# A change to a kernel

A Trainium2 kernel in Tile for eight cores. Each change is traced through the code before it is run; then its result is given, and at the end why.

## The inputs

From the reference program:

~~~python
D_MODEL = 1024
BATCH = 1
SEQ = 256
DEPTH = 2
GRID_W = 64
CTX_LEN = 256
D_FF = 2816
N_MOD = 9
N_BRANCH = 3
FOURIER_GROUPS = 4
FOURIER_CH = 64
RET_HEADS = 6
RET_QK = 32
RET_V = 64
RET_CHUNK = 128
DIFF_HEADS = 6
DIFF_QK = 32
DIFF_V = 64
Q_BLOCK = 128
ROPE_BASE = 10000.0
EPS = 1e-6
F_W = FOURIER_GROUPS * FOURIER_CH
RET_QW = RET_HEADS * RET_QK
RET_VW = RET_HEADS * RET_V
DIFF_QW = DIFF_HEADS * 2 * DIFF_QK
DIFF_VW = DIFF_HEADS * DIFF_V
D_IN = F_W + 2 * RET_QW + 2 * RET_VW + 2 * DIFF_QW + DIFF_VW + N_BRANCH * D_MODEL
kernel_name = "hybrid_fourier_retention_diffattn_dit"
_drawn_inputs = setup_float32
def setup_float32(seed: int = 0) -> dict:
    key = jax.random.key(0)
    ks = jax.random.split(key, 20)
    f32 = jnp.float32
    def nrm(k, shape, scale):
        return jax.random.normal(k, shape, f32) * scale
    base_logit = jnp.log(2.0 ** (5.0 + jnp.arange(RET_HEADS, dtype=f32)) - 1.0)
    return {
        "x": nrm(ks[0], (BATCH, SEQ, D_MODEL), 1.0),
        "c": nrm(ks[1], (BATCH, D_MODEL), 1.0),
        "ctx": nrm(ks[2], (BATCH, CTX_LEN, D_MODEL), 1.0),
        "c_ctx": nrm(ks[3], (D_MODEL,), 1.0),
        "w_ada": nrm(ks[4], (DEPTH, D_MODEL, N_MOD * D_MODEL), 0.5 * D_MODEL ** -0.5),
        "b_ada": nrm(ks[5], (DEPTH, N_MOD * D_MODEL), 0.02),
        "norm_g": 1.0 + nrm(ks[6], (DEPTH, 3, D_MODEL), 0.02),
        "ffn_w1": nrm(ks[7], (DEPTH, 2, D_MODEL, D_FF), D_MODEL ** -0.5),
        "ffn_w3": nrm(ks[8], (DEPTH, 2, D_MODEL, D_FF), D_MODEL ** -0.5),
        "ffn_w2": nrm(ks[9], (DEPTH, 2, D_FF, D_MODEL), D_FF ** -0.5),
        "w_in": nrm(ks[10], (DEPTH, D_MODEL, D_IN), D_MODEL ** -0.5),
        "ret_decay_logit": base_logit + nrm(ks[11], (DEPTH, 2, RET_HEADS), 0.01),
        "diff_lambda": nrm(ks[12], (DEPTH, 4, DIFF_QK), 0.1),
        "diff_subln": 1.0 + nrm(ks[13], (DEPTH, DIFF_V), 0.02),
        "w_branch_f": nrm(ks[14], (DEPTH, F_W, D_MODEL), F_W ** -0.5),
        "w_branch_r": nrm(ks[15], (DEPTH, RET_VW, D_MODEL), RET_VW ** -0.5),
        "w_branch_d": nrm(ks[16], (DEPTH, DIFF_VW, D_MODEL), DIFF_VW ** -0.5),
        "w_out": nrm(ks[17], (DEPTH, D_MODEL, D_MODEL), D_MODEL ** -0.5),
        "final_g": 1.0 + nrm(ks[18], (D_MODEL,), 0.02),
    }
def setup_float32(seed=0):
    import zlib
    import numpy as np
    out = dict(_drawn_inputs(seed))
    spreads = {}
    factors = {'norm_g': 5.538, 'diff_subln': 26.972, 'final_g': 8.547}
    for name, (base, spread) in spreads.items():
        noise = np.random.default_rng([zlib.crc32(name.encode()), seed]).standard_normal(out[name].shape)
        drawn = base * np.exp(spread * noise) if base else spread * noise
        out[name] = jnp.asarray(drawn.astype(out[name].dtype))
    for name, factor in factors.items():
        out[name] = (out[name] * factor).astype(out[name].dtype)
    return out
def setup_inputs():
    return {k: jnp.asarray(v).astype(jnp.bfloat16) for k, v in setup_float32(0).items()}
~~~

## The kernel

This version passes the check below. Parts that the changes do not touch are left out, as marked.

~~~python
import math
import numpy as np
import ml_dtypes
from concourse import mybir, bass
ALL = ("core_a", "core_b", "hbm")
D = 1024
# ... lines 7 to 14 stand in the diff
        "w_branch_f": (None, None, ALL),
        "w_branch_r": (None, None, ALL),
        "w_branch_d": (None, None, ALL),
        "w_out": (None, ALL, None),
    }
def _tables():
    L = 256
    order = np.array([32 * s + 16 * t + q for t in range(2) for s in range(8) for q in range(16)])
    pos = order.astype(np.float64)
    inv_r = 10000.0 ** (-np.arange(0, 32, 2) / 32.0)
    inv_a = 10000.0 ** (-np.arange(0, 16, 2) / 16.0)
    rows = (order // 64).astype(np.float64)
    cols = (order % 64).astype(np.float64)
# ... lines 28 to 40 left out
    big = np.concatenate([tabA, tabB, tabC, delta.reshape(128, 512)], 1).astype(np.float32)
    ang = 2 * np.pi * np.outer(order, order) / L
    cl = np.cos(ang) / 16.0
    sl = -np.sin(ang) / 16.0
    lt = np.stack([cl.reshape(2, 128, L), sl.reshape(2, 128, L)], 0)
    lt = lt.transpose(2, 0, 1, 3).reshape(128, 4 * L)
    angc = 2 * np.pi * np.outer(np.arange(64), np.arange(64)) / 64
    cc, sc = np.cos(angc) / 8.0, np.sin(angc) / 8.0
    cst = np.concatenate(
        [np.concatenate([cc[:, 32 * h:32 * h + 32], sc[:, 32 * h:32 * h + 32]], 1) for h in range(2)], 1
    )
    ident = np.eye(128)
    sel = np.tile(np.eye(16), (8, 1))
# ... lines 54 to 60 stand in the diff
    f16 = mybir.dt.float16
    f32 = mybir.dt.float32
    AF = mybir.ActivationFunctionType
    ALU = mybir.AluOpType
    AX = mybir.AxisListType
    G = [list(range(8))]
    V, S, T, P = nc.vector, nc.scalar, nc.tensor, nc.gpsimd
# ... lines 68 to 77 stand in the diff
    def wdma(out, in_):
        i = nc.sync.dma_start(out=out, in_=in_)
        ins_ = i.ins if hasattr(i, "ins") else i
        if len(chain) >= DEPTH:
            tc.add_manual_dep(ins_, chain[-DEPTH].name,
                              mybir.DependencyInfo(mybir.DependencyClass.Sync, mybir.DependencyReason.DATA),
                              reason="pace weight loads")
        chain.append(ins_)
        return i
    def nm(b):
        uid[0] += 1
        return f"{b}_{uid[0]}"
    with tc.sbuf_pool(name="const", bufs=1) as cp, tc.sbuf_pool(name="wts", bufs=1) as wp, \
            tc.sbuf_pool(name="act", bufs=2) as ap, tc.psum_pool(name="ps", bufs=8) as pp:
        def ps(dt=f32):
            return pp.tile([128, 512 if dt == f32 else 1024], dt, name=nm("ps"), tag="ps")
        def at(shape, dt, tag, bufs=2):
            return ap.tile(shape, dt, name=nm(tag), tag=tag, bufs=bufs)
# ... lines 96 to 116 stand in the diff
        ident = small[:, 0:128]
        blk = small[:, 128:256]
# ... lines 119 to 128 stand in the diff
            w = wp.tile([128, 8, n], bf, name=f"wada{l}_{p}", tag=f"wada{p}" if p in (0, 4) else "wadam", bufs=1 if p in (0, 4) else 2)
            src = ins["w_ada"][l].rearrange("(k p) f -> p k f", p=128)
            if p < 4:
                src = src[:, :, 2048 * p:2048 * (p + 1)][:, :, bass.ds(pid * 256, 256)]
            else:
# ... lines 134 to 153 stand in the diff
            W["ffn", l, f] = (w1, w3, w2)
        def load_mix(l):
            wm = wp.tile([128, 8, 640], bf, name=f"wm{l}", tag="wm", bufs=1)
            src = ins["w_in"][l].rearrange("(k p) f -> p k f", p=128)
            def seg(dst, base, n, total, idx):
                wdma(wm[:, :, dst:dst + n], src[:, :, base:base + total][:, :, bass.ds(idx * n, n)])
# ... lines 160 to 164 left out
            seg(448, 0, 64, 256, pid // 2)
# ... lines 166 to 171 left out
            for w0, n, rows, nme in ((8, 2, 128, "w_branch_f"), (0, 4, 96, "w_branch_r"), (4, 4, 96, "w_branch_d")):
                bsrc = ins[nme][l].rearrange("(r a c) n -> a r c n", a=n, c=16)
                for a in range(n):
                    wdma(wb[0:rows, w0 + a, :], bsrc[a])
            wo = wp.tile([128, D], bf, name=f"wo{l}", tag="wo", bufs=1)
            wdma(wo[:], ins["w_out"][l])
            W["mix", l] = (wm, wg, wb, wo)
        def prep_mix(l):
            wm = W["mix", l][0]
            for k in range(0, 8, 4):
                ks = slice(k, k + 4)
                for (s0, d0, grp, hw) in ((0, 128, 4, 16), (64, 192, 8, 8), (320, 256, 8, 8)):
                    a = wm[:, ks, s0:s0 + grp * hw].rearrange("p k (g h) -> p k g h", h=hw)
                    b = wm[:, ks, d0:d0 + grp * hw].rearrange("p k (g h) -> p k g h", h=hw)
# ... lines 186 to 193 stand in the diff
        tabA, tabB, tabC = big[:, 0:256], big[:, 256:512], big[:, 512:768]
        delta = big[:, 768:1280]
        cst = ct([128, 64], bf, "cst")
        wdma(cst[:], cst_d[:, bass.ds((pid % 2) * 64, 64)])
        wdma(small[:, 400:1424], small_d[:, 400:1424])
        lg_raw = ct([128, 4, 1], bf, "lg_raw")
        wdma(lg_raw[:], ins["ret_decay_logit"].rearrange("l d h -> (l d) h")[:, bass.ds(hd, 1)].partition_broadcast(128))
        lv = ct([128, 256], bf, "lv")
# ... lines 202 to 207 stand in the diff
        load_ffn(1, 0)
# ... lines 209 to 229 stand in the diff
                mods[l, s] = ct([128, 9, 8], f32, f"mods{l}{s}")
        def ada(l, plist):
            np_ = sum(2 if p < 4 else 1 for p in plist)
            pt = ps()
            i = 0
            for p in plist:
                for a in range(2 if p < 4 else 1):
                    for k in range(8):
                        T.matmul(pt[:, 4 * i:4 * i + 4], lhsT=wada[l, p][:, k, 128 * a:128 * a + 128],
                                 rhs=sc[:, k, :], start=(k == 0), stop=(k == 7))
                    i += 1
            mine = at([128, 2 * np_], f32, f"mmine{np_}", 1)
            pv4 = pt[:, 0:4 * np_].rearrange("p (i h s) -> p i h s", h=2, s=2)
            mv = mine[:].rearrange("p (i s) -> p i s", s=2)
            V.tensor_copy(mv, pv4[:, :, 0, :])
            V.tensor_tensor(out=mv, in0=mv, in1=pv4[:, :, 1, :], op=ALU.add)
            every = at([128, 8, 2 * np_], f32, f"mall{np_}", 1)
            with tc.collective(replica_groups=G, shared_outs=[every[:]], sems=1, stream="m") as cc:
                inc = cc.remote_dma_broadcast_einops(every[:], mine[:], remote_sem=cc.sems[0], repeat="R p f -> S p R f")
                cc.wait_inc(cc.sems[0], inc, acquire=[every[:]])
            ev = every[:].rearrange("p r (i s) -> p r i s", s=2)
            bias = bg if l == 0 else bg2
            i = 0
            for p in plist:
                for s in range(2):
                    if p < 4:
                        V.tensor_tensor(
                            out=mods[l, s][:, 2 * p:2 * p + 2, :].rearrange("p j k -> p (j k)").rearrange("p (r a) -> p r a", a=2),
                            in0=ev[:, :, i:i + 2, s],
                            in1=bias[:, 16 * p:16 * p + 16].rearrange("p (r a) -> p r a", a=2), op=ALU.add)
                    else:
                        V.tensor_tensor(out=mods[l, s][:, 8, :], in0=ev[:, :, i, s], in1=bias[:, 64:72], op=ALU.add)
                i += 2 if p < 4 else 1
        Acoef, Gcoef = {}, {}
        def derive_A(l, n):
            for s in range(2):
                a = ct([128, 8], f32, f"A{l}{n}{s}")
# ... lines 267 to 272 stand in the diff
                a = ct([128, 8], f32, f"G{l}{n}{s}")
# ... lines 274 to 287 stand in the diff
        def norm_stats(s, A):
# ... lines 289 to 308 stand in the diff
            w = 512 if hl else 256
            hb = at([128, 512], f16, f"hb{s}", 1)
            hv = hb[:, 0:256].rearrange("p (k t) -> p k t", k=8)
            if hl:
                V.tensor_tensor(out=xn[:], in0=xn[:], in1=bk(B), op=ALU.add)
                V.tensor_copy(hv, xn[:])
                V.tensor_tensor(out=hb[:, 256:512].rearrange("p (k t) -> p k t", k=8), in0=xn[:], in1=hv, op=ALU.subtract)
            else:
                V.tensor_tensor(out=hv, in0=xn[:], in1=bk(B), op=ALU.add)
            hg = at([128, 8, 512], f16, f"hg{s}", 1)
            hgw = hg[:].rearrange("p r w -> p (r w)")[:, 0:8 * w].rearrange("p (r w) -> p r w", r=8)
            with tc.collective(replica_groups=G, shared_outs=[hg[:]], sems=1, stream=STR[s]) as cc:
                inc = cc.remote_dma_broadcast_einops(hgw, hb[:, 0:w], remote_sem=cc.sems[0], repeat="R p f -> S p R f")
                cc.wait_inc(cc.sems[0], inc, acquire=[hg[:]])
            return hgw.rearrange("p r (k t q) -> p k t r q", t=2, q=16)
        def send_y(s, y, hl=False):
            w = 4096 if hl else 2048
            rv = at([128, 4096], f16, f"hg{s}", 1)
            with tc.collective(replica_groups=G, shared_outs=[rv[:]], sems=1, stream=STR[s]) as cc:
                inc = cc.remote_dma_broadcast_einops(
                    rv[:, 0:w], y[:, 0:w], remote_sem=cc.sems[0], rearrange="R (S q) f -> S (R q) f")
                cc.wait_inc(cc.sems[0], inc, acquire=[rv[:]])
            return rv, w
        def residual(s, rvw, l, n):
            rv, w = rvw
            pt = ps()
# ... lines 335 to 343 left out
        def down(s, gs, wsl, hl=False, mid=None):
            y = at([128, 4096], f16, f"y{s}", 1)
            n = len(gs)
            for t in range(2):
                if t == 1 and mid is not None:
                    mid()
                for h in range(2):
                    pt = ps()
# ... lines 352 to 362 left out
        def ffn_up(s, hg, l, f):
            w1, w3, w2 = W["ffn", l, f]
            hl = l == 0 and f == 0
            nk = 16 if hl else 8
            gs, idx = [], []
            for mi, (m0, mw) in enumerate(MT):
# ... lines 369 to 382 left out
                else:
                    V.scalar_tensor_tensor(out=g[0:mw, 0:256], in0=t[0:mw, :], scalar=1.0 / 32, in1=pa[0:mw, 256:512], op0=ALU.mult, op1=ALU.mult)
                    gs.append(g[0:mw, 0:256])
                    idx.append(mi)
            return gs, (lambda i: w2[0:MT[idx[i]][1], idx[i], :]), hl
        z = ct([128, 4], f32, "z")
        za = ct([128, 4], f32, "za")
        lg = ct([128, 4], f32, "lg")
        nlg = ct([128, 4], f32, "nlg")
        lg256 = ct([128, 4], f32, "lg256")
        lam_init = [0.8 - 0.6 * math.exp(-0.3 * l) for l in range(2)]
        lvp = ct([128, 4, 32], f32, "lvp")
        lsum = ct([128, 4], f32, "lsum")
# ... lines 396 to 401 stand in the diff
            S.activation(za[:], za[:], AF.Exp)
            S.activation(za[:], za[:], AF.Ln, bias=1.0)
            V.tensor_scalar(out=lg[:], in0=z[:], scalar1=0.0, scalar2=None, op0=ALU.min)
            V.tensor_tensor(out=lg[:], in0=lg[:], in1=za[:], op=ALU.subtract)
            V.tensor_scalar(out=nlg[:], in0=lg[:], scalar1=-1.0, scalar2=None, op0=ALU.mult)
            V.tensor_scalar(out=lg256[:], in0=lg[:], scalar1=256.0, scalar2=None, op0=ALU.mult)
            lv4 = lv[:].rearrange("p (a b d) -> p a b d", b=2, d=32)
            V.tensor_tensor(out=lvp[:], in0=lv4[:, :, 0, :], in1=lv4[:, :, 1, :], op=ALU.mult)
            V.reduce_sum(lsum[:], lvp[:], axis=AX.X)
            S.activation(lsum[:], lsum[:], AF.Exp)
            l2 = lsum[:].rearrange("p (l a) -> p l a", a=2)
            V.tensor_tensor(out=nlam[:], in0=l2[:, :, 1], in1=l2[:, :, 0], op=ALU.subtract)
# ... lines 414 to 417 left out
        def decay(l):
            f_, b_ = 2 * l, 2 * l + 1
            d = at([128, 4, 256], f32, "D", 1)
            t1 = at([128, 512], f32, "ropeA", 1)
            dx = d[:, 2:4, :].rearrange("p a b -> p (a b)")
            dc = d[:, 0:2, :].rearrange("p a b -> p (a b)")
            V.tensor_scalar(out=t1[:], in0=delta, scalar1=lg[:, f_:f_ + 1], scalar2=None, op0=ALU.mult)
            V.scalar_tensor_tensor(out=t1[:], in0=delta, scalar=nlg[:, b_:b_ + 1], in1=t1[:], op0=ALU.mult, op1=ALU.min)
            S.activation(t1[:], t1[:], AF.Exp)
            V.scalar_tensor_tensor(out=dx, in0=delta, scalar=0.0, in1=t1[:], op0=ALU.is_equal, op1=ALU.add)
            t2 = at([128, 512], f32, "ropeC", 1)
            S.activation(t2[:], delta, AF.Exp, scale=lg[:, f_:f_ + 1], bias=lg256[:, f_:f_ + 1])
            S.activation(dc, delta, AF.Exp, scale=nlg[:, b_:b_ + 1], bias=lg256[:, b_:b_ + 1])
            V.tensor_tensor(out=dc, in0=dc, in1=t2[:], op=ALU.add)
            Dm[l] = d
        SCL = 32.0 ** -0.5
        def project(l, s, hg, kv):
            wm = W["mix", l][0]
            kr, kd, vt = kv
# ... lines 437 to 439 left out
            def proj(dst, col, m, lo=False):
                nk = 16 if (lo and hl) else 8
# ... lines 442 to 447 left out
            res = {}
# ... lines 449 to 458 left out
            if full:
                qa = at([32, 256], f16, f"qa{s}", 1)
                qd = at([128, 2, 256], f16, f"qd{s}", 1)
                res["qa"], res["qd"] = qa, qd
            if s == 0:
# ... lines 464 to 476 left out
                split(kd[:, :, 256:512], tcc[64:128, :])
            else:
                S.activation(kr[0:32, 0:256], pa[32:64, 0:256], AF.Copy, scale=SCL)
                if full:
                    V.tensor_copy(qa[0:32, :], pa[0:32, 0:256])
                    split(qd, pa[64:128, 0:256])
                pc = ps()
                proj(pc[64:128, 0:256], 320, 64, True)
                split(kd[:, :, 0:256], pc[64:128, 0:256])
            if not full:
                return None
            pd = ps()
            proj(pd[:, 0:256], 384, 128)
# ... lines 490 to 498 stand in the diff
            res["X"], res["uT"] = X, uT
            return res
        def gates(l, s, hg):
            wg = W["mix", l][1]
            gt = at([128, 3, 256], f32, f"gt{s}", 1)
            for b in range(3):
                pg = ps()
                for k in range(8):
# ... lines 507 to 516 stand in the diff
            fab = at([128, 128], f16, f"fab{s}", 1)
            S.copy(fab[:], fa[:, 0:128])
            fy = ps()
            n = 0
            for t in range(2):
                for j in range(2):
                    T.matmul(fy[0:32, 0:256], lhsT=fab[:, 64 * t + 32 * j:64 * t + 32 * j + 32],
                             rhs=small[:, LT + 512 * j + 256 * t:LT + 512 * j + 256 * t + 256], start=(n == 0), stop=(n == 3))
# ... lines 525 to 564 stand in the diff
            for t in range(nt):
# ... lines 566 to 577 stand in the diff
                i1 = cc.remote_dma_broadcast_einops(fg[:], fT[:], remote_sem=cc.sems[0], repeat="R (a c) t -> S (R c) a t", sizes={"a": 2, "c": 16})
                i2 = cc.remote_dma_broadcast_einops(og[:], o[:], remote_sem=cc.sems[0], repeat="R (a c) t -> S (R c) a t", sizes={"a": 8, "c": 16})
                cc.wait_inc(cc.sems[0], i1 + i2, acquire=[og[:], fg[:]])
            return og, fg
        def merge(l, s, gt, og, fg):
            wb, wo = W["mix", l][2], W["mix", l][3]
            acc = None
            for b, (w0, n, src, rows) in enumerate(((8, 2, fg, 128), (0, 4, og, 96), (4, 4, og, 96))):
                pm = ps()
                for i in range(n):
                    si = i if b < 2 else 4 + i
                    T.matmul(pm[:, 0:256], lhsT=wb[0:rows, w0 + i, :], rhs=src[0:rows, si, :], start=(i == 0), stop=(i == n - 1))
                V.scalar_tensor_tensor(out=gt[:, b, :], in0=gt[:, b, :], scalar=1.0, in1=pm[:, 0:256], op0=ALU.add, op1=ALU.mult)
            V.tensor_tensor(out=gt[:, 0, :], in0=gt[:, 0, :], in1=gt[:, 1, :], op=ALU.add)
# ... lines 592 to 605 stand in the diff
            u = ffn_up(0, hg[0], l, f)
            residual(1, rv[1], l, n)
            def nrm():
                hg[1] = norm_gather(1, *after)
            rv[0] = down(0, *u, mid=nrm)
# ... lines 611 to 661 stand in the diff
        for k in range(8):
            T.transpose(pt[0:32, 128 * k:128 * k + 128], fb[:, k, :], ident)
        ob = at([32, 1024], bf, "rT0", 1)
        V.tensor_copy(ob[:], pt[0:32, :])
        oa = at([128, 2048], bf, "y0", 1)
        with tc.collective(replica_groups=G, shared_outs=[oa[:]], sems=1, stream="x") as cc:
            inc = cc.remote_dma_broadcast_einops(oa[:], ob[:], remote_sem=cc.sems[0], repeat="R (t q) f -> S (R q) (t f)", sizes={"t": 2, "q": 16})
# ... lines 669 to 672 left out
~~~

## The check

Each version is built for the chip and then run in the instruction-level simulator with its race detector on. The run must end, and the outputs must be finite and agree with the reference within bounds. A version can fail by a data race, a semaphore race, a deadlock, NaN or inf, wrong values, a read of memory that it has not written, or a refusal by the build. The simulator fills memory that was never written with NaN and refuses most reads of bytes that still belong to an earlier tile. Tile gives a tile its slot at its first write; tiles of one tag take their slots in the order in which the code first writes them, while other ready work may be reordered; a deadlock over slots is found when the kernel is built.

## Change 1, to the kernel above

~~~diff
--- before.py
+++ after.py
@@ -7,8 +7,6 @@
 FF = 352
 def input_shard_spec():
     return {
-        "x": (None, ALL, None),
-        "ctx": (None, ALL, None),
         "ffn_w1": (None, None, None, ALL),
         "ffn_w3": (None, None, None, ALL),
         "ffn_w2": (None, None, ALL, None),
@@ -54,7 +52,11 @@
     blk = np.kron(np.eye(2), np.ones((64, 64))) / 64.0
     ones = np.ones((128, 128)) / 1024.0
     small = np.concatenate([ident, blk, ones, sel, lt], 1)
-    return big, small.astype(ml_dtypes.bfloat16), np.concatenate([cst, cst], 0).astype(ml_dtypes.bfloat16)
+    hi = np.float32(np.asarray(1e-6).astype(ml_dtypes.bfloat16))
+    eps = np.ones((2, 384))
+    eps[0, 0:128] = hi
+    eps[1, 0:128] = 1e-6 - float(hi)
+    return eps.astype(ml_dtypes.bfloat16), big, small.astype(ml_dtypes.bfloat16), np.concatenate([cst, cst], 0).astype(ml_dtypes.bfloat16)
 def kernel(tc, ins, outs):
     nc = tc.nc
     bf = mybir.dt.bfloat16
@@ -68,10 +70,11 @@
     out = outs[0]
     pid = nc.partition_id()
     hd = nc.snap(pid % 6) if hasattr(nc, "snap") else pid % 6
-    big_np, small_np, cst_np = _tables()
+    eps_np, big_np, small_np, cst_np = _tables()
     big_d = nc.inline_tensor(big_np, name="tab_big")
     small_d = nc.inline_tensor(small_np, name="tab_small")
     cst_d = nc.inline_tensor(cst_np, name="tab_cst")
+    eps_d = nc.inline_tensor(eps_np, name="tab_eps")
     uid = [0]
     chain = []
     DEPTH = 3
@@ -96,21 +99,20 @@
         def ct(shape, dt, name):
             return cp.tile(shape, dt, name=name)
         i32 = mybir.dt.int32
-        def rsqrt(src, n, tag):
-            m = at([128, n], f32, tag + "m", 1)
+        def rsqrt(m, n, tag):
             y = at([128, n], f32, tag + "y", 1)
             a = at([128, n], f32, tag + "a", 1)
-            V.tensor_scalar(out=m[:], in0=src, scalar1=1e-6, scalar2=None, op0=ALU.add)
-            V.tensor_scalar(out=a[:].bitcast(i32), in0=m[:].bitcast(i32), scalar1=1, scalar2=None, op0=ALU.arith_shift_right)
-            V.tensor_scalar(out=y[:].bitcast(i32), in0=a[:].bitcast(i32), scalar1=-1.0, scalar2=float(0x5F375A86), op0=ALU.mult, op1=ALU.add)
-            for _ in range(2):
-                V.tensor_tensor(out=a[:], in0=y[:], in1=y[:], op=ALU.mult)
-                V.scalar_tensor_tensor(out=a[:], in0=a[:], scalar=-0.5, in1=m[:], op0=ALU.mult, op1=ALU.mult)
-                V.scalar_tensor_tensor(out=y[:], in0=a[:], scalar=1.5, in1=y[:], op0=ALU.add, op1=ALU.mult)
+            V.tensor_scalar(out=y[:].bitcast(i32), in0=m.bitcast(i32), scalar1=-0.5, scalar2=float(0x5F375A86), op0=ALU.mult, op1=ALU.add)
+            V.tensor_tensor(out=a[:], in0=y[:], in1=y[:], op=ALU.mult)
+            V.tensor_tensor(out=a[:], in0=a[:], in1=m, op=ALU.mult)
+            V.scalar_tensor_tensor(out=a[:], in0=a[:], scalar=-10.0 / 3.0, in1=a[:], op0=ALU.add, op1=ALU.mult)
+            V.scalar_tensor_tensor(out=y[:], in0=a[:], scalar=5.0, in1=y[:], op0=ALU.add, op1=ALU.mult)
             return y
         rowsA = ct([128, 128], bf, "rowsA")
-        rowsB = ct([88, 128], bf, "rowsB")
+        rowsB = ct([72, 128], bf, "rowsB")
+        rowsC = ct([16, 128], bf, "rowsC")
         small = ct([128, 1424], bf, "small")
+        epst = ct([2, 384], bf, "epst")
         ident16 = ct([128, 128], f16, "ident16")
         xs = ct([32, 1024], bf, "xs_in")
         cs_ = ct([32, 1024], bf, "cs_in")
@@ -119,10 +121,6 @@
         ones = small[:, 256:384]
         sel = small[:, 384:400]
         LT = 400
-        nc.sync.dma_start(out=rowsB[72:80, :], in_=ins["c"].rearrange("o (t p) -> (o t) p", p=128))
-        nc.sync.dma_start(out=rowsB[80:88, :], in_=ins["c_ctx"].rearrange("(t p) -> t p", p=128))
-        nc.sync.dma_start(out=rowsB[0:72, :], in_=ins["b_ada"][1].rearrange("(t p) -> t p", p=128))
-        nc.scalar.dma_start(out=small[:, 0:400], in_=small_d[:, 0:400])
         wada = {}
         def load_ada(l, p):
             n = 256 if p < 4 else 128
@@ -134,20 +132,27 @@
                 src = src[:, :, 8192:9216][:, :, bass.ds(pid * 128, 128)]
             wdma(w[:], src)
             wada[l, p] = w
+        nc.sync.dma_start(out=rowsC[0:8, :], in_=ins["c"].rearrange("o (t p) -> (o t) p", p=128))
+        nc.sync.dma_start(out=rowsC[8:16, :], in_=ins["c_ctx"].rearrange("(t p) -> t p", p=128))
+        load_ada(0, 0)
+        nc.scalar.dma_start(out=small[:, 0:400], in_=small_d[:, 0:400])
+        raw = {}
+        for s, nme in ((1, "ctx"), (0, "x")):
+            raw[s] = at([128, 2, 1024], bf, f"y{s}", 1)
+            src = ins[nme][0].rearrange("(s t q) f -> t s q f", t=2, q=16)
+            for t in range(2):
+                nc.scalar.dma_start(out=raw[s][:, t, :], in_=src[t])
+        nc.sync.dma_start(out=rowsA[0:72, :], in_=ins["b_ada"][0].rearrange("(t p) -> t p", p=128))
+        nc.sync.dma_start(out=rowsA[72:120, :], in_=ins["norm_g"].rearrange("l n (t p) -> (l n t) p", p=128))
+        nc.sync.dma_start(out=rowsA[120:128, :], in_=ins["final_g"].rearrange("(t p) -> t p", p=128))
         V.tensor_copy(ident16[:], ident)
-        load_ada(0, 0)
-        nc.scalar.dma_start(out=xs[:], in_=ins["x"][0])
-        nc.scalar.dma_start(out=cs_[:], in_=ins["ctx"][0])
-        nc.scalar.dma_start(out=rowsA[0:72, :], in_=ins["b_ada"][0].rearrange("(t p) -> t p", p=128))
-        nc.scalar.dma_start(out=rowsA[72:120, :], in_=ins["norm_g"].rearrange("l n (t p) -> (l n t) p", p=128))
-        nc.scalar.dma_start(out=rowsA[120:128, :], in_=ins["final_g"].rearrange("(t p) -> t p", p=128))
         W = {}
         def load_ffn(l, f):
             w1 = wp.tile([128, 8, FF], bf, name=f"w1_{l}{f}", tag="w1", bufs=3)
             w3 = wp.tile([128, 8, FF], bf, name=f"w3_{l}{f}", tag="w3", bufs=3)
             w2 = wp.tile([128, 3, D], bf, name=f"w2_{l}{f}", tag="w2", bufs=3)
-            for w, nme in ((w1, "ffn_w1"), (w3, "ffn_w3")):
-                for k in (0, 4):
+            for k in (0, 4):
+                for w, nme in ((w1, "ffn_w1"), (w3, "ffn_w3")):
                     wdma(w[:, k:k + 4, :], ins[nme][l, f][128 * k:128 * k + 512].rearrange("(k p) f -> p k f", p=128))
             for i, r in ((0, 128), (1, 128), (2, 96)):
                 wdma(w2[0:r, i, :], ins["ffn_w2"][l, f][128 * i:128 * i + r, :])
@@ -186,8 +191,12 @@
                     for o in range(2):
                         S.copy(b[:, :, o::2, :], a[:, :, 1 - o::2, :])
         load_ffn(0, 0)
-        for p in range(1, 5):
-            load_ada(0, p)
+        load_ada(0, 1)
+        load_ada(0, 2)
+        wdma(xs[:], ins["x"][0][bass.ds(pid * 32, 32), :])
+        wdma(cs_[:], ins["ctx"][0][bass.ds(pid * 32, 32), :])
+        wdma(epst[:], eps_d[:])
+        wdma(rowsB[:], ins["b_ada"][1].rearrange("(t p) -> t p", p=128))
         load_mix(0)
         big = ct([128, 1280], f32, "big")
         wdma(big[:], big_d[:])
@@ -202,6 +211,8 @@
         wdma(lv[:], ins["diff_lambda"].rearrange("l a d -> (l a d)").partition_broadcast(128))
         sub_raw = ct([128, 2], bf, "sub_raw")
         wdma(sub_raw[64:128, :], ins["diff_subln"].rearrange("l v -> v l"))
+        load_ada(0, 3)
+        load_ada(0, 4)
         load_ffn(0, 1)
         for p in range(5):
             load_ada(1, p)
@@ -209,21 +220,25 @@
         load_mix(1)
         load_ffn(1, 1)
         bg = ct([128, 128], f32, "bg")
-        bg2 = ct([128, 88], f32, "bg2")
+        bg2 = ct([128, 72], f32, "bg2")
+        cT = ct([128, 16], f32, "cT")
         pt = ps(bf)
-        T.transpose(pt[:, 0:88], rowsB[:], ident[0:88, 0:88])
-        V.tensor_copy(bg2[:], pt[:, 0:88])
-        pt = ps(bf)
-        T.transpose(pt[:, 0:128], rowsA[:], ident)
-        V.tensor_copy(bg[:], pt[:, 0:128])
+        T.transpose(pt[:, 0:16], rowsC[:], ident[0:16, 0:16])
+        V.tensor_copy(cT[:], pt[:, 0:16])
         th = ct([128, 16], f32, "th_c")
-        S.activation(th[:], bg2[:, 72:88], AF.Tanh, scale=0.5)
-        V.scalar_tensor_tensor(out=th[:], in0=th[:], scalar=1.0, in1=bg2[:, 72:88], op0=ALU.add, op1=ALU.mult)
+        S.activation(th[:], cT[:], AF.Tanh, scale=0.5)
+        V.scalar_tensor_tensor(out=th[:], in0=th[:], scalar=1.0, in1=cT[:], op0=ALU.add, op1=ALU.mult)
         V.tensor_scalar(out=th[:], in0=th[:], scalar1=0.5, scalar2=None, op0=ALU.mult)
         sc = ct([128, 8, 4], f16, "sc")
         thv = th[:].rearrange("p (s k) -> p k s", s=2)
         V.tensor_copy(sc[:, :, 0:2], thv)
         V.tensor_tensor(out=sc[:, :, 2:4], in0=thv, in1=sc[:, :, 0:2], op=ALU.subtract)
+        fg_s = ct([128, 8], f32, "fg_s")
+        def small_params():
+            pt = ps(bf)
+            T.transpose(pt[:, 0:128], rowsA[:], ident)
+            V.tensor_copy(bg[:], pt[:, 0:128])
+            V.tensor_scalar(out=fg_s[:], in0=bg[:, 120:128], scalar1=0.375, scalar2=None, op0=ALU.mult)
         mods = {}
         for l in range(2):
             for s in range(2):
@@ -267,6 +282,8 @@
                 off = 72 + (l * 3 + n) * 8
                 V.scalar_tensor_tensor(out=a[:], in0=mods[l, s][:, 3 * n + 1, :], scalar=1.0, in1=bg[:, off:off + 8],
                                        op0=ALU.add, op1=ALU.mult)
+                if l + n > 0:
+                    V.tensor_scalar(out=a[:], in0=a[:], scalar1=0.375, scalar2=None, op0=ALU.mult)
                 Acoef[l, n, s] = (a[:], mods[l, s][:, 3 * n, :])
         def derive_G(l, n):
             for s in range(2):
@@ -274,14 +291,53 @@
                 V.tensor_scalar(out=a[:], in0=mods[l, s][:, 3 * n + 2, :], scalar1=0.5 if n == 1 else 8.0, scalar2=None, op0=ALU.mult)
                 Gcoef[l, n, s] = a[:]
         STR = ["x", "c"]
-        xT = []
-        for s, src in enumerate((xs, cs_)):
-            pt = ps(bf)
-            for k in range(8):
-                T.transpose(pt[:, 32 * k:32 * k + 32], src[:, 128 * k:128 * k + 128], ident[0:32, 0:32])
-            t = ct([128, 8, 32], f32, f"xT{s}")
-            V.tensor_copy(t[:].rearrange("p k t -> p (k t)"), pt[:, 0:256])
-            xT.append(t)
+        xT = [ct([128, 8, 32], f32, f"xT{s}") for s in range(2)]
+        def own_rows():
+            for s, src in enumerate((xs, cs_)):
+                pt = ps(bf)
+                for k in range(8):
+                    T.transpose(pt[:, 32 * k:32 * k + 32], src[:, 128 * k:128 * k + 128], ident[0:32, 0:32])
+                V.tensor_copy(xT[s][:].rearrange("p k t -> p (k t)"), pt[:, 0:256])
+        def first_stats(s):
+            ss = at([128, 2], f32, f"ss{s}", 1)
+            for t in range(2):
+                junk = at([128, 1024], bf, "rT0" if t == 0 else "aT0", 1)
+                if t == 0:
+                    S.activation(junk[:], raw[s][:, t, :], AF.Square, accum_out=ss[:, t:t + 1])
+                else:
+                    V.scalar_tensor_tensor(out=junk[:], in0=raw[s][:, t, :], scalar=1.0, in1=raw[s][:, t, :], op0=ALU.mult, op1=ALU.mult,
+                                           accum_out=ss[:, t:t + 1])
+            V.tensor_scalar(out=ss[:], in0=ss[:], scalar1=1.0 / 1024, scalar2=1e-6, op0=ALU.mult, op1=ALU.add)
+            r = rsqrt(ss[:], 2, f"r0{s}")
+            V.tensor_scalar(out=r[:], in0=r[:], scalar1=0.375, scalar2=None, op0=ALU.mult)
+            dgs = []
+            for t in range(2):
+                dg = at([128, 2, 128], f16, f"dg{s}", 2)
+                V.tensor_scalar(out=dg[:, 0, :], in0=ident, scalar1=r[:, t:t + 1], scalar2=None, op0=ALU.mult)
+                V.scalar_tensor_tensor(out=dg[:, 1, :], in0=ident, scalar=r[:, t:t + 1], in1=dg[:, 0, :], op0=ALU.mult, op1=ALU.subtract)
+                dgs.append(dg)
+            return dgs
+        def first_h(s, dg):
+            A, B = Acoef[0, 0, s]
+            hg = at([128, 8, 512], f16, f"hg{s}", 1)
+            hv = hg[:].rearrange("p r (j t) -> p (r j) t", j=2)
+            for kk in range(4):
+                pt = ps()
+                for k in (2 * kk, 2 * kk + 1):
+                    for t in range(2):
+                        for j in range(2):
+                            o = 256 * (k % 2) + 128 * t
+                            T.matmul(pt[:, o:o + 128], lhsT=raw[s][:, t, 128 * k:128 * k + 128], rhs=dg[t][:, j, :], start=(j == 0), stop=(j == 1))
+                for k in (2 * kk, 2 * kk + 1):
+                    src = pt[:, 256 * (k % 2):256 * (k % 2) + 256]
+                    t32 = at([128, 256], f32, f"ft{s}", 2)
+                    S.activation(t32[:], src, AF.Identity, scale=A[:, k:k + 1], bias=B[:, k:k + 1])
+                    if k % 2 == 0:
+                        V.tensor_copy(hv[:, k, :], t32[:])
+                    else:
+                        S.copy(hv[:, k, :], t32[:])
+                    V.tensor_tensor(out=hv[:, 8 + k, :], in0=t32[:], in1=hv[:, k, :], op=ALU.subtract)
+            return hv
         def bk(ap_):
             return ap_.unsqueeze(2).to_broadcast([128, 8, 32])
         stat = {}
@@ -289,20 +345,16 @@
             sq = at([128, 8, 32], bf, f"sq{s}", 1)
             S.activation(sq[:], xT[s][:], AF.Square)
             xa = at([128, 8, 32], f32, f"xn{s}", 1)
-            if A is not None:
-                V.tensor_tensor(out=xa[:], in0=xT[s][:], in1=bk(A), op=ALU.mult)
+            V.tensor_tensor(out=xa[:], in0=xT[s][:], in1=bk(A), op=ALU.mult)
             pt = ps()
+            T.matmul(pt[:, 0:32], lhsT=epst[:, 0:128], rhs=epst[:, 128:160], start=True, stop=False)
             for k in range(8):
-                T.matmul(pt[:, 0:32], lhsT=ones, rhs=sq[:, k, :], start=(k == 0), stop=(k == 7))
+                T.matmul(pt[:, 0:32], lhsT=ones, rhs=sq[:, k, :], start=False, stop=(k == 7))
             r = rsqrt(pt[:, 0:32], 32, f"rq{s}")
             return xa, r
-        def norm_gather(s, l, n, pre=None):
+        def norm_gather(s, l, n):
             A, B = Acoef[l, n, s]
-            if pre is None:
-                xa, r = norm_stats(s, A)
-            else:
-                xa, r = pre
-                V.tensor_tensor(out=xa[:], in0=xT[s][:], in1=bk(A), op=ALU.mult)
+            xa, r = norm_stats(s, A)
             xn = at([128, 8, 32], f32, f"gy{s}", 1)
             V.tensor_tensor(out=xn[:], in0=xa[:], in1=r[:].unsqueeze(1).to_broadcast([128, 8, 32]), op=ALU.mult)
             hl = l == 0 and n < 2
@@ -396,6 +448,9 @@
         nlam = ct([128, 2], f32, "nlam")
         subl = ct([128, 2], f32, "subl")
         def aux():
+            pt = ps(bf)
+            T.transpose(pt[:, 0:72], rowsB[:], ident[0:72, 0:72])
+            V.tensor_copy(bg2[:], pt[:, 0:72])
             V.tensor_copy(z[:], lg_raw[:].rearrange("p a o -> p (a o)"))
             V.tensor_scalar(out=za[:], in0=z[:], scalar1=-1.0, scalar2=None, op0=ALU.mult)
             V.tensor_tensor(out=za[:], in0=za[:], in1=z[:], op=ALU.min)
@@ -490,9 +545,9 @@
             X = at([128, 256], f32, f"X{s}", 1)
             gh = at([64, 256], f32, f"gh{s}", 1)
             S.activation(X[0:64, :], pd[0:64, 0:256], AF.Tanh, scale=0.5)
-            S.activation(gh[:], pd[0:64, 0:256], AF.Copy, scale=0.5)
+            S.activation(gh[:], pd[0:64, 0:256], AF.Copy, scale=0.1875)
             V.scalar_tensor_tensor(out=X[0:64, :], in0=X[0:64, :], scalar=1.0, in1=gh[:], op0=ALU.add, op1=ALU.mult)
-            V.memset(X[64:128, :], 1.0)
+            V.memset(X[64:128, :], 0.375)
             V.tensor_scalar(out=X[64:128, :], in0=X[64:128, :], scalar1=subl[64:128, l:l + 1], scalar2=None, op0=ALU.mult)
             uT = at([128, 256], f16, f"uT{s}", 1)
             V.tensor_copy(uT[64:128, :], pd[64:128, 0:256])
@@ -507,10 +562,8 @@
                     T.matmul(pg[:, 0:256], lhsT=wg[:, k, b, :], rhs=hg[:, k], start=(k == 0), stop=(k == 7))
                 S.activation(gt[:, b, :], pg[:, 0:256], AF.Tanh, scale=0.5)
             return gt
-        def heads(l, s, res, kv):
-            kr, kd, vt = kv
-            qa, qd, X, uT = res["qa"], res["qd"], res["X"], res["uT"]
-            nt = 4 if s == 0 else 2
+        def fourier(s, res):
+            uT = res["uT"]
             fa = ps()
             for t in range(2):
                 T.matmul(fa[:, 64 * t:64 * t + 64], lhsT=uT[64:128, 128 * t:128 * t + 128], rhs=cst[64:128, :], start=True, stop=True)
@@ -525,40 +578,66 @@
                     n += 1
             fT = at([32, 256], f16, f"fT{s}", 1)
             S.copy(fT[:], fy[0:32, 0:256])
-            aT = at([128, nt, 256], f16, f"aT{s}", 1)
+            res["fT"] = fT
+        def scores(l, s, res, kv):
+            kr, kd, vt = kv
+            qa, qd = res["qa"], res["qd"]
+            nt = 4 if s == 0 else 2
             nk = 128 * nt
+            mx = at([128, 4], f32, f"mx{s}", 1)
+            sm = at([128, 4], f32, f"sm{s}", 1)
+            prs = []
+            pairs = ((0, 0), (1, 0), (0, 1)) if l == 0 else ((0, 0),)
             for qt in range(2):
-                pr = at([128, 2, nk], f16, f"pr{s}", 1)
-                mx = at([128, 2], f32, f"mx{s}", 2)
-                sm = at([128, 2], f32, f"sm{s}", 2)
-                pss = []
+                pr = at([128, 2, nk], f16, f"pr{s}", 2)
+                if nt == 2:
+                    b = ps()
+                    dst = [b[:, 0:256], b[:, 256:512]]
+                else:
+                    dst = [ps()[:], ps()[:]]
                 for m in range(2):
                     p0 = 64 + 32 * m
-                    sp = ps()
-                    pairs = ((0, 0), (1, 0), (0, 1)) if l == 0 else ((0, 0),)
                     for i, (qi, ki) in enumerate(pairs):
-                        T.matmul(sp[:, 0:nk], lhsT=qd[p0:p0 + 32, qi, 128 * qt:128 * qt + 128], rhs=kd[p0:p0 + 32, ki, 0:nk],
+                        T.matmul(dst[m], lhsT=qd[p0:p0 + 32, qi, 128 * qt:128 * qt + 128], rhs=kd[p0:p0 + 32, ki, 0:nk],
                                  start=(i == 0), stop=(i == len(pairs) - 1), tile_position=(p0, 0))
-                    V.reduce_max(mx[:, m:m + 1], sp[:, 0:nk], axis=AX.X)
-                    pss.append(sp)
-                V.tensor_scalar(out=mx[:], in0=mx[:], scalar1=-SCL, scalar2=None, op0=ALU.mult)
+                c = 2 * qt
+                if nt == 2:
+                    V.reduce_max(mx[:, c:c + 2], b[:].rearrange("p (m k) -> p m k", m=2), axis=AX.X)
+                else:
+                    for m in range(2):
+                        V.reduce_max(mx[:, c + m:c + m + 1], dst[m], axis=AX.X)
+                V.tensor_scalar(out=mx[:, c:c + 2], in0=mx[:, c:c + 2], scalar1=-SCL, scalar2=None, op0=ALU.mult)
                 for m in range(2):
-                    S.activation(pr[:, m, :], pss[m][:, 0:nk], AF.Exp, scale=SCL, bias=mx[:, m:m + 1], accum_out=sm[:, m:m + 1])
-                V.reciprocal(sm[:], sm[:])
-                V.tensor_scalar(out=sm[:, 1:2], in0=sm[:, 1:2], scalar1=nlam[:, l:l + 1], scalar2=None, op0=ALU.mult)
-                a = at([128, nk], f16, f"a{s}", 2)
-                V.tensor_scalar(out=pr[:, 0, :], in0=pr[:, 0, :], scalar1=sm[:, 0:1], scalar2=None, op0=ALU.mult)
-                V.scalar_tensor_tensor(out=a[:], in0=pr[:, 1, :], scalar=sm[:, 1:2], in1=pr[:, 0, :], op0=ALU.mult, op1=ALU.add)
-                tp = ps(f16)
-                for t in range(nt):
-                    T.transpose(tp[:, 128 * t:128 * t + 128], a[:, 128 * t:128 * t + 128], ident16[:])
-                S.copy(aT[:, :, 128 * qt:128 * qt + 128], tp[:, 0:nk].rearrange("p (t q) -> p t q", q=128))
+                    S.activation(pr[:, m, :], dst[m], AF.Exp, scale=SCL, bias=mx[:, c + m:c + m + 1], accum_out=sm[:, c + m:c + m + 1])
+                prs.append(pr)
             rT = at([128, nt, 256], bf, f"rT{s}", 1)
             d = Dm[l]
-            for t in range(nt):
+            for t in range(0, nt, 2):
                 rp = ps()
-                T.matmul(rp[:, 0:256], lhsT=kr[0:32, 128 * t:128 * t + 128], rhs=qa[0:32, :], start=True, stop=True)
-                V.tensor_tensor(out=rT[:, t, :], in0=rp[:, 0:256], in1=d[:, (4 - nt) + t, :], op=ALU.mult)
+                for u in (0, 1):
+                    T.matmul(rp[:, 256 * u:256 * u + 256], lhsT=kr[0:32, 128 * (t + u):128 * (t + u) + 128], rhs=qa[0:32, :], start=True, stop=True)
+                V.tensor_tensor(out=rT[:, t:t + 2, :], in0=rp[:].rearrange("p (a b) -> p a b", a=2), in1=d[:, (4 - nt) + t:(6 - nt) + t, :], op=ALU.mult)
+            res["prs"], res["sm"], res["rT"] = prs, sm, rT
+        def weigh(l, s, res):
+            nt = 4 if s == 0 else 2
+            prs, sm = res["prs"], res["sm"]
+            aT = at([128, nt, 256], f16, f"aT{s}", 1)
+            for qt in range(2):
+                c = 2 * qt
+                V.reciprocal(sm[:, c:c + 2], sm[:, c:c + 2])
+                dg = at([128, 2, 128], f16, f"dg{s}", 2)
+                V.tensor_scalar(out=dg[:, 0, :], in0=ident16[:], scalar1=sm[:, c:c + 1], scalar2=None, op0=ALU.mult)
+                V.tensor_scalar(out=dg[:, 1, :], in0=ident16[:], scalar1=sm[:, c + 1:c + 2], scalar2=nlam[:, l:l + 1], op0=ALU.mult, op1=ALU.mult)
+                tp = ps()
+                for t in range(nt):
+                    for m in range(2):
+                        T.matmul(tp[:, 128 * t:128 * t + 128], lhsT=prs[qt][:, m, 128 * t:128 * t + 128], rhs=dg[:, m, :], start=(m == 0), stop=(m == 1))
+                S.copy(aT[:, :, 128 * qt:128 * qt + 128], tp[:, 0:128 * nt].rearrange("p (t q) -> p t q", q=128))
+            res["aT"] = aT
+        def values(s, res, kv):
+            vt = kv[2]
+            nt = 4 if s == 0 else 2
+            rT, aT = res["rT"], res["aT"]
             po = ps()
             for t in range(nt):
                 T.matmul(po[0:64, 0:256], lhsT=vt[:, t, 0:64], rhs=rT[:, t, :], start=(t == 0), stop=(t == nt - 1))
@@ -566,12 +645,16 @@
                 T.matmul(po[64:128, 0:256], lhsT=vt[:, t, 64:128], rhs=aT[:, t, :], start=(t == 0), stop=(t == nt - 1))
             sq = at([128, 256], bf, f"osq{s}", 1)
             S.activation(sq[:], po[:, 0:256], AF.Square)
+            res["po"], res["sq"] = po, sq
+        def readout(s, res):
+            po, X, fT = res["po"], res["X"], res["fT"]
             pq = ps()
-            T.matmul(pq[:, 0:256], lhsT=blk, rhs=sq[:], start=True, stop=True)
+            T.matmul(pq[:, 0:256], lhsT=epst[:, 0:128], rhs=epst[:, 128:384], start=True, stop=False)
+            T.matmul(pq[:, 0:256], lhsT=blk, rhs=res["sq"][:], start=False, stop=True)
+            V.tensor_tensor(out=X[:], in0=X[:], in1=po[:, 0:256], op=ALU.mult)
             rs = rsqrt(pq[:, 0:256], 256, "ro")
-            V.tensor_tensor(out=rs[:], in0=rs[:], in1=X[:], op=ALU.mult)
             o = at([128, 256], f16, f"o{s}", 1)
-            V.tensor_tensor(out=o[:], in0=rs[:], in1=po[:, 0:256], op=ALU.mult)
+            V.tensor_tensor(out=o[:], in0=rs[:], in1=X[:], op=ALU.mult)
             og = at([128, 8, 256], f16, f"y{s}", 1)
             fg = at([128, 2, 256], f16, f"fgx{s}", 1)
             with tc.collective(replica_groups=G, shared_outs=[og[:], fg[:]], sems=1, stream=STR[s]) as cc:
@@ -592,14 +675,17 @@
             mx = at([128, 256], f16, f"mixd{s}", 1)
             V.tensor_tensor(out=mx[:], in0=gt[:, 0, :], in1=gt[:, 2, :], op=ALU.add)
             return down(s, [mx[:]], lambda i: wo[:])
-        pre = [norm_stats(i, None) for i in (0, 1)]
+        hg, rv = {}, {}
+        dgc = first_stats(1)
         ada(0, [0])
+        small_params()
         derive_A(0, 0)
-        hg, rv = {}, {}
-        for s in (1, 0):
-            hg[s] = norm_gather(s, 0, 0, pre[s])
-        def pair(l, f, n, after, mid=None):
+        hg[1] = first_h(1, dgc)
+        dgx = first_stats(0)
+        def pair(l, f, n, after, mid=None, xh=None):
             u = ffn_up(1, hg[1], l, f)
+            if xh is not None:
+                hg[0] = xh()
             rv[1] = down(1, *u)
             if mid is not None:
                 mid()
@@ -611,51 +697,64 @@
             residual(0, rv[0], l, n)
             hg[0] = norm_gather(0, *after)
         def ada_rest():
-            ada(0, [1, 2, 3, 4])
+            ada(0, [1, 2])
             derive_G(0, 0)
             derive_A(0, 1)
             derive_G(0, 1)
-            derive_A(0, 2)
-            derive_G(0, 2)
+            own_rows()
             aux()
             decay(0)
             prep_mix(0)
-        def ada_next():
-            ada(1, [0, 1, 2, 3, 4])
-            for n in range(3):
-                derive_A(1, n)
-                derive_G(1, n)
-            decay(1)
         def kv_tiles():
             return (at([32, 512], f16, "kr", 1), at([128, 2, 512], f16, "kd", 1), at([128, 4, 128], f16, "vt", 1))
-        pair(0, 0, 0, (0, 1), ada_rest)
+        pair(0, 0, 0, (0, 1), ada_rest, lambda: first_h(0, dgx))
         kv = kv_tiles()
         r, gt, og = {}, {}, {}
         r[1] = project(0, 1, hg[1], kv)
-        og[1] = heads(0, 1, r[1], kv)
+        ada(0, [3, 4])
+        derive_A(0, 2)
+        derive_G(0, 2)
+        scores(0, 1, r[1], kv)
+        fourier(1, r[1])
         r[0] = project(0, 0, hg[0], kv)
+        weigh(0, 1, r[1])
+        values(1, r[1], kv)
+        scores(0, 0, r[0], kv)
         gt[1] = gates(0, 1, hg[1])
-        og[0] = heads(0, 0, r[0], kv)
+        og[1] = readout(1, r[1])
+        fourier(0, r[0])
+        ada(1, [0, 1, 2])
         gt[0] = gates(0, 0, hg[0])
+        weigh(0, 0, r[0])
+        values(0, r[0], kv)
+        og[0] = readout(0, r[0])
         rv[1] = merge(0, 1, gt[1], *og[1])
         rv[0] = merge(0, 0, gt[0], *og[0])
+        ada(1, [3, 4])
+        for n in range(3):
+            derive_A(1, n)
+            derive_G(1, n)
         residual(1, rv[1], 0, 1)
         hg[1] = norm_gather(1, 0, 2)
         residual(0, rv[0], 0, 1)
         hg[0] = norm_gather(0, 0, 2)
-        pair(0, 1, 2, (1, 0), ada_next)
+        pair(0, 1, 2, (1, 0), lambda: decay(1))
         pair(1, 0, 0, (1, 1), lambda: prep_mix(1))
         kv = kv_tiles()
         project(1, 1, hg[1], kv)
         r = project(1, 0, hg[0], kv)
-        og = heads(1, 0, r, kv)
+        scores(1, 0, r, kv)
+        fourier(0, r)
         gt = gates(1, 0, hg[0])
+        weigh(1, 0, r)
+        values(0, r, kv)
+        og = readout(0, r)
         rv = merge(1, 0, gt, *og)
         residual(0, rv, 1, 1)
         h = norm_gather(0, 1, 2)
         u = ffn_up(0, h, 1, 1)
         residual(0, down(0, *u), 1, 2)
-        xn, rr = norm_stats(0, bg[:, 120:128])
+        xn, rr = norm_stats(0, fg_s[:])
         fb = at([128, 8, 32], bf, "fb", 1)
         V.tensor_tensor(out=fb[:], in0=xn[:], in1=rr[:].unsqueeze(1).to_broadcast([128, 8, 32]), op=ALU.mult)
         pt = ps(bf)
~~~

### Trace

1. Hunks in the diff's order.
   - The shard spec drops `x` and `ctx`, so each core sees all 256 rows.
   - `_tables` adds `eps` [2,384].
   - `rsqrt` takes `m` itself and makes one step instead of two.
   - `rowsB` shrinks to 72 rows; `rowsC` and `epst` are new.
   - The early DMAs are regrouped: `rowsC`, `load_ada(0, 0)`, `small`, then `raw[s]` in tags `y1`/`y0`, then `rowsA`.
   - `load_ffn` interleaves w1 and w3.
   - `load_ada(0, 3)` and `(0, 4)` move behind `sub_raw`.
   - `bg2` becomes 72 wide, `cT` is new, and the transpose into `bg` moves into `small_params()`.
   - Factors of 0.375 enter `derive_A`, `fg_s` and `X`.
   - `first_stats` and `first_h` replace the first gather (tags `ss`, `dg`, `hg`, `ft`, `rT0`, `aT0`); `own_rows` replaces the top-level transposes into `xT`.
   - `heads` is split into `fourier`, `scores`, `weigh`, `values` and `readout`.
   - The main sequence is reordered and `ada` is called five times.

2. Does the shorter `rsqrt` still give an inverse root? With a = m·y², the lines give (a − 10/3)·a, then (… + 5)·y, which is y(5 − 10a/3 + a²). Times 0.375 this is y(15 − 10a + 3a²)/8, the third-order step. A seed error of 3.4% leaves about 1e-4. The factor must be present once for each user. `first_stats` multiplies `r` by 0.375. `derive_A` scales when `l + n > 0`, so only (0,0), which uses `first_stats`, is left out. `fg_s` covers the final norm. `X` carries 0.1875 = 0.5·0.375 on the lower half and 0.375 on the upper. Each user is covered exactly once.

3. Is epsilon still added? `lhsT=epst[:, 0:128]` holds hi in row 0 and 1e-6 − hi in row 1, against ones in columns 128 to 383. K=2 gives 1e-6. That matmul has `start=True` and the rest have `start=False`, in one group. `wdma(epst[:], eps_d[:])` writes the bytes first.

4. Token order in `raw`: `src[t]` has rows 32s+16t+q, placed on partition 16s+q. `first_h` puts block t at columns 128t, so column 128t+16s+q agrees with the old `p k t r q` order. `hv` is 16 × 256: k=0 writes hv 0 and 8, k=7 writes 7 and 15, high parts before low parts as in the old 512-wide `hb`. `raw[1]` sits in `y1`; the next writer of that tag, `down(1, *u)`, comes after `first_h(1, dgc)` in the code.

5. Can the weight loads lock up? `wadam` has two slots: (0,1), (0,2). Then (0,3) needs (0,1) back, released by `ada(0, [1, 2])`, which needs only loads ahead of it in `chain`. (1,1) takes the slot of (0,2); (1,2) takes the slot of (0,3), released by `ada(0, [3, 4])`. (1,3) needs (1,1), released by `ada(1, [0, 1, 2])`, whose three weights precede it. `aux`, `decay(0)` and `prep_mix(0)` read `rowsB`, `big` and `wm`, all issued ahead of (0,3). No cycle appears.

6. New names and moved reads: who writes `bg`, and when is it first read? The only printed write is inside
   `def small_params():` … `V.tensor_copy(bg[:], pt[:, 0:128])`.
   The reads are in `ada`: `bias = bg if l == 0 else bg2`, then for p=0, s=0
   `in1=bias[:, 16 * p:16 * p + 16]`, that is `bg[:, 0:16]`; in `derive_A`, `bg[:, off:off + 8]`; and in `small_params()` itself, behind the write, `bg[:, 120:128]`. The main sequence is

   `dgc = first_stats(1)`
   `ada(0, [0])`
   `small_params()`
   `derive_A(0, 0)`

   So the trace meets `ada(0, [0])` first. Its matmuls fill `pt`, `mine` is broadcast, `every` arrives, and the add into `mods[0, 0][:, 0:2, :]` takes `bg[:, 0:16]`. At that point `small_params()` has not been traced.

7. Could scheduling put the copy ahead of the add? Tile derives its edges from the access history in program order. The add reads `bg`, the later `tensor_copy` writes it, so the edge is write-after-read: the copy is held behind the add. Reordering cannot turn that into the needed order. Could another write precede it? The old transpose, which ran before any `ada`, is deleted by the hunk at `bg = ct([128, 128], f32, "bg")`; the lines between there and the main sequence that write shared constants name `bg2`, `cT`, `th`, `sc` and `fg_s`. `ada` itself is printed whole and has no call to `small_params`. `ct` is called for `bg` only once, so no earlier generation of `bg` exists. The tile gets its slot only at its first write, and the read of 128 × 16 fp32 comes before that.

8. Is the same true of `bg2`? Its write is in `aux()`, inside `ada_rest`, and its first read is `ada(1, [0, 1, 2])`, later. `fg_s` is written in `small_params` and read at the end. `xT` is written in `own_rows()`, before `residual(1, …)`. Only `bg` is read too early.

9. PSUM in `scores` for s=1: `dst = [b[:, 0:256], b[:, 256:512]]` puts both m into one bank, with `tile_position=(p0, 0)` at row tiles 64 and 96. The Trainium skill's PSUM page says that two TensorE writes from different row tiles into one bank and quadrant can collide, and that software must keep them apart. Formerly each m had its own `ps()`. Queue order alone separates the m=0 and m=1 matmuls here, so this is a real hazard; whether the checker tracks row tiles is not shown. It lies well after the first `ada`.

10. `weigh`: diagonal matrices hold sm and sm·nlam, two fp32 pointer scalars of one dtype, and `prs` uses two buffers for two `qt`. Each t region is a sequential group of m=0, 1. `readout` multiplies `X` by `po` with one PSUM input. These close.

11. Weighing: the row-tile bank sharing in step 9 is possible and late. The read of `bg` in step 6 is met in the first `ada`, on every schedule, before any block output exists. Its bytes have no writer before it, so the forecast is a refused read of never-written memory; if it were let through, the NaN fill would spread into `mods`, which is the second choice.

Verdict before the run: it reads memory that it has not written, or goes out of bounds (chance of passing: 4 in 100).

### Result

The version read memory that it had not written, or went out of bounds.

~~~text
concourse.bass_interp.WorkerFailure: Worker process crashed during simulation: 1 (exit code 1), 3 (exit code 1), 4 (exit code 1), 5 (exit code 1), 8 (exit code 1)
Worker 1 raised RuntimeError: Attempt to read data for sbuf tensor bg_277 (id: 51) accessed memory that's uninitialized
(The other workers' errors are in this exception's `raised`, and on stderr.)
~~~

## Trying a fix

Step 6 found this. Worker 1's message names `bg_277` (id 51), the tile that `ada(0, [0])` reads as `bias[:, 16 * p:16 * p + 16]` before `small_params()` writes it. The repair must trace that write first; `bg2`, `fg_s` and `xT` already have theirs ahead of their reads.

~~~diff
--- before.py
+++ after.py
@@ -678,6 +678,6 @@
         hg, rv = {}, {}
         dgc = first_stats(1)
+        small_params()
         ada(0, [0])
-        small_params()
         derive_A(0, 0)
         hg[1] = first_h(1, dgc)
~~~

The copy into all 128 columns of `bg` now precedes the bias add, which becomes a read after write. Its inputs, `rowsA` and `ident`, are loaded without needing `ada`, and its one `ps` tile adds no slot, so no lock arises. The remaining risk is what the early stop hid: `scores` for s=1 puts row tiles 64 and 96 into one bank, and later values were never compared. Passing still looks likelier. Chance of passing: 77 in 100.

The patched version failed with a data race.

~~~text
concourse.bass_interp.WorkerRaceCondition: Worker process crashed during simulation: 1 (exit code 1), 3 (exit code 1), 4 (exit code 1), 5 (exit code 1), 6 (exit code 1), 7 (exit code 1), 8 (exit code 1)
Worker 1 raised bass_rust.PsumBankConflict: PSUM bank conflict (core 0): PE WRITE(ps_127_1231) and the earlier PE WRITE(ps_127_1231) both use PSUM bank 1, partitions 0-31, and nothing orders them: the earlier instruction is PE instruction #1066 and engine PE is only synchronized with PE instructions through #990. PSUM collision: two Tensor Engine matmuls from different row tiles (stationary operands at SBUF partitions 64 and 96, tiling mode 32x128) write the same PSUM bank quadrant (partitions 0-127 and 0-127) without ordering. The PE array runs different row tiles of one tiling mode concurren [cut]
[cut]
~~~

### A second try, on top of the first

The message no longer names `bg`: the first fault is gone and another that it hid now shows, the hazard of step 9. Worker 1 reports two PE writes of `ps_127_1231`, in bank 1, partitions 0-31, with stationary operands at partitions 64 and 96. The earlier is instruction #1066, while PE is synchronized with PE only through #990. For `nt == 2`, `scores` takes one `b = ps()` and splits its bank between m=0 and m=1. Their `p0` is 64 and 96, their outputs cover all 128 partitions, and queue order is all that separates these row tiles. Different columns do not help. This repair gives each m its own bank, as `heads` did; `dst` is the one place that does this for every `qt`, and each maximum then reads its own tile. The printed `rp` and `fa` groups each keep one row tile.

~~~diff
--- before.py
+++ after.py
@@ -591,9 +591,6 @@
             for qt in range(2):
                 pr = at([128, 2, nk], f16, f"pr{s}", 2)
-                if nt == 2:
-                    b = ps()
-                    dst = [b[:, 0:256], b[:, 256:512]]
-                else:
-                    dst = [ps()[:], ps()[:]]
+                b = [ps(), ps()]
+                dst = [b[0][:, 0:nk], b[1][:, 0:nk]]
                 for m in range(2):
                     p0 = 64 + 32 * m
@@ -602,9 +599,6 @@
                                  start=(i == 0), stop=(i == len(pairs) - 1), tile_position=(p0, 0))
                 c = 2 * qt
-                if nt == 2:
-                    V.reduce_max(mx[:, c:c + 2], b[:].rearrange("p (m k) -> p m k", m=2), axis=AX.X)
-                else:
-                    for m in range(2):
-                        V.reduce_max(mx[:, c + m:c + m + 1], dst[m], axis=AX.X)
+                for m in range(2):
+                    V.reduce_max(mx[:, c + m:c + m + 1], dst[m], axis=AX.X)
                 V.tensor_scalar(out=mx[:, c:c + 2], in0=mx[:, c:c + 2], scalar1=-SCL, scalar2=None, op0=ALU.mult)
                 for m in range(2):
~~~

Two live `ps` tiles never share a bank, so row tiles 64 and 96 now write different banks. Both streams take two score tiles for each `qt`, four in all of eight slots, as `heads` did; each is free after its maximum and `Exp`, so no lock should arise. Everything after `scores` is still unrun: the diagonal products in `weigh`, the reordered gathers and the final values could hide a third fault. Passing looks likelier. Chance of passing: 80 in 100.

The patched version passed the check.

The last run passed, so the two edits together meet the check; the patched version was not run on a chip. The patch cures both faults: `bg` is written ahead of its first read, and m=0 and m=1 write separate banks. It gives up the bank shared by both m for `nt == 2` and the single `reduce_max` over them. The printed lines show no other place to mend.

## Why change 1 failed

Tile builds its edges from the order of the code. A write that the code places after a read becomes a write after a read, and no schedule can put it first. Before the change `V.tensor_copy(bg[:], pt[:, 0:128])` stood at top level, ahead of every `ada` call.

The second fault has its own rule. Tile leaves two TensorE accesses to one PSUM bank within one tile, with no other engine's access to it between them, in queue order alone, and the Trainium skill's PSUM page says that this is not enough for writes from different row tiles to one bank and quadrant: software has to keep them apart. Before the change each m took its own `sp = ps()`, so the two row tiles wrote different banks.

A chip would be harmed by the first fault too: by the code's own order the add takes whatever bytes the SBUF held, so `mods[0, 0]` and `mods[0, 1]` would carry arbitrary shift and scale terms (not run). By the same page, colliding matmuls can raise an error or leave silently wrong sums (not run).

The trace in hindsight. The forecast was right. Step 6 decided it: it set the single printed write of `bg` against the read in `ada(0, [0])`, and step 7 showed that Tile's edge holds the copy behind the add. The message names `bg`, as forecast.

Steps 6 and 7 hold. Step 7's list of the shared constants that the code above the main sequence writes is too short: `xT`, `lg` and `nlam`, among others, are also written in the lines between; none of them is `bg`, so its conclusion stands.

Step 9 called the shared bank in `scores` a real hazard and left open whether the checker tracks row tiles. The first try's run settles that: with `bg` mended, the run stopped on this very pair of row tiles. The trace had put both faults in the right order. The patched version ran to the end, which bears out step 5's finding of no cycle for that version.

To carry over. When a change moves a constant's only write into a helper function, find the first call that reads that constant and check that the helper is called before it in the code, since Tile orders accesses by the code's order. When a change packs matmuls into one PSUM bank, check that no two of them from different row tiles of one tiling mode write the same quadrant of it unless a wait or an explicit drain orders them, since queue order does not keep such row tiles apart.
